# A change to a kernel

A Trainium2 kernel in raw Bass. Each change is traced through the code before it is run; then its result is given, and at the end why.

## The inputs

From the reference program:

~~~python
D_MODEL = 1024
BATCH = 1
SEQ = 1024
DEPTH = 2
DEC_BATCH = 8
DEC_SEQ = 1
PAST_LEN = 256
PAGE_SIZE = 128
N_A_LAYERS = DEPTH // 2
N_B_LAYERS = DEPTH - N_A_LAYERS
GROUP_SIZE = 16
N_GROUPS = D_MODEL // GROUP_SIZE
STATE_DIM = 64
N_HEADS = 8
HEAD_DIM = D_MODEL // N_HEADS // 2
ROT_DIM = HEAD_DIM // 4
ROPE_THETA = 500000.0
D_FF = ((8 * D_MODEL // 3 + 255) // 256) * 256
Q_BLOCK = 128
EPS = 1e-5
NEG = -1e30
kernel_name = "yoco_s5_diffattn_step"
~~~

The reference program's inputs, by name, type and shape:

~~~text
x_prompt: float32 [1, 1024, 1024]
x_sample: float32 [8, 1, 1024]
cache_k: float32 [20, 128, 8, 2, 64]
cache_v: float32 [20, 128, 8, 128]
state_ssm_re: float32 [1, 8, 64, 64]
state_ssm_im: float32 [1, 8, 64, 64]
page_table: int32 [8, 2]
mix_norm: float32 [2, 1024]
ffn_norm: float32 [2, 1024]
kv_norm: float32 [1024]
final_norm: float32 [1024]
ssm_a_re: float32 [1, 64, 64]
ssm_a_im: float32 [1, 64, 64]
ssm_log_dt: float32 [1, 64]
ssm_b_re: float32 [1, 64, 64, 16]
ssm_b_im: float32 [1, 64, 64, 16]
ssm_c_re: float32 [1, 64, 16, 64]
ssm_c_im: float32 [1, 64, 16, 64]
ssm_d: float32 [1, 1024]
glu_w_a: float32 [1, 1024, 1024]
glu_w_b: float32 [1, 1024, 1024]
w_q: float32 [1, 1024, 1024]
w_k: float32 [1024, 1024]
w_v: float32 [1024, 1024]
lambda_q1: float32 [1, 64]
lambda_k1: float32 [1, 64]
lambda_q2: float32 [1, 64]
lambda_k2: float32 [1, 64]
subln: float32 [1, 128]
w_o: float32 [1, 1024, 1024]
ffn_w_gate: float32 [2, 1024, 2816]
ffn_w_up: float32 [2, 1024, 2816]
ffn_w_down: float32 [2, 2816, 1024]
~~~

## The kernel

This version passes the check below. Parts that the changes do not touch are left out, as marked.

~~~python
import math
from contextlib import ExitStack
import numpy as np
import concourse.bass as bass
from concourse import mybir
F32 = mybir.dt.float32
F32R = mybir.dt.float32r
BF16 = mybir.dt.bfloat16
I32 = mybir.dt.int32
ALU = mybir.AluOpType
ACT = mybir.ActivationFunctionType
AXX = mybir.AxisListType.X
AXY = mybir.AxisListType.XY
ds = bass.ds
P = 128
DM = 1024
KT = DM // P
SEQ = 1024
NS = 8
T = SEQ + NS
NC = 3
CW = T // NC
TB = CW // 4
DFF = 2816
FT = DFF // P
NIT = FT // 2
NH = 8
HC = 16
HD = 64
ROT = 16
EPS = 1e-5
PAGE = 128
NPG = 2
NG = 64
ST = 64
L = 8
NB = SEQ // L
PAIRS = NG // 2
PARTS = 4
PP = PAIRS // PARTS
GP = NG // PARTS
KQ = KT // PARTS
NW = 9
NJ, NI = 16, 8
NN = NW + NJ + NI
BW = NS + NB
HW_ = NS + 1 + NB
UW = 2 * NS + NB
XCH = 8
LAM_INIT = 0.8 - 0.6 * math.exp(-0.3)
TWO_PI = 2.0 * math.pi
MAGIC = 12582912.0
# ... lines 53 to 56 left out
SIN_SCALE = 6.283185
PI_SCALE = 3.1415925
HALF_PI = 1.57079625
N_UNITS = 2 * KT + 2 * (3 * FT) + 3 * KT + KT
SEG1 = 108
U_GLU, U_FFN0 = 0, 2 * KT
U_KVQ = U_FFN0 + 3 * FT
U_O = U_KVQ + 3 * KT
U_FFN1 = U_O + KT
GL0, DN0, OP0 = 3, 8, 6
def build(nc, d):
    ctx = ExitStack()
    with ctx:
        top = [((nc.sbuf_base + 31) // 32) * 32]
        def place(name, shape, dt, at=None):
            size = int(np.prod(shape[1:])) * (2 if dt == BF16 else 4)
            size = (size + 31) // 32 * 32
            if at is None:
                at = top[0]
                top[0] += size
                return nc.alloc_sbuf_tensor_at(name, shape, dt, offset=at)
            off = at[0]
            at[0] += size
            assert at[0] <= at[1], (name, at)
            return nc.alloc_sbuf_tensor_at(name, shape, dt, offset=off)
        def sem(name):
            return ctx.enter_context(nc.semaphore(name))
        X_AT = top[0]
        X = place("X", [P, KT, T], F32)
        RAW_AT = top[0]
# ... lines 87 to 89 left out
        ident = place("ident", [P, P], F32)
# ... lines 91 to 111 left out
        kS = place("kS", [P, KT, NS], F32)
        vS = place("vS", [P, NH, NS], F32)
        dsc = place("dsc", [P, 16], F32)
        tmpd = place("tmpd", [P, 72], F32)
        ACT_AT = top[0]
        act_hi = place("act_hi", [P, KT, T], F32R)
        act_lo = place("act_lo", [P, KT, T], F32R)
        HID_AT = top[0]
        hid_hi = place("hid_hi", [P, 2, 2, T], F32R)
        hid_lo = place("hid_lo", [P, 2, 2, T], F32R)
        MISC_AT = top[0]
        END = nc.sbuf_usable_end
# ... lines 124 to 127 left out
        R = place("R", [P, T], F32, misc)
        gate = place("gate", [P, NC, CW], F32, misc)
        Z = nc.alloc_sbuf_tensor_at("Z", [P, KT, T], F32, offset=HID_AT)
        Y = nc.alloc_sbuf_tensor_at("Y", [P, KT, T], F32, offset=ACT_AT)
# ... lines 132 to 158 left out
        H = [place(f"H{i}", [P, 2, PP, HW_], F32, ra) for i in range(2)]
# ... lines 160 to 162 left out
        RT = place("RT", [P, PP, 2, P], F32, rb)
# ... lines 164 to 166 left out
        TM = place("TM", [P, PP, 2, P], F32, rb)
# ... lines 168 to 188 left out
        cosr = place("cosr", [P, T], F32, re_)
        sinr = place("sinr", [P, T], F32, re_)
        rf = [ACT_AT, HID_AT]
        kh = place("kh", [P, 2, 2, SEQ // 2], F32, rf)
        qd = place("qd", [P, 2, 2, SEQ], F32, rf)
        vT = nc.alloc_sbuf_tensor_at("vT", [P, 2, SEQ], F32, offset=RAW_AT)
        vtok = place("vtok", [P, 2, KT, P], F32, rf)
        prob = place("prob", [P, 2, 2, SEQ], F32, rf)
        wmix = place("wmix", [P, 2, SEQ], F32, rf)
        wT = place("wT", [P, 2, SEQ], F32, rf)
        O = nc.alloc_sbuf_tensor_at("O", [P, NH, KT, P], F32, offset=HID_AT)
        rq = [RAW_AT + 2 * 16384, RAW_AT + 2 * 16384 + 8192]
        osq = place("osq", [P, KT, P], F32, rq)
        sums = place("sums", [P, 2, NH * KT], F32, rq)
        esq = place("esq", [P, NH * KT], F32, rq)
        rg = [MISC_AT, END]
        kpg = place("kpg", [P, 2, DM], F32, rg)
        qb = place("qb", [P, 2, DM], F32, rg)
        stok = place("stok", [P, NPG, NS * HC], F32, rg)
        newl = place("newl", [P, NS, HC], F32, rg)
        p2 = place("p2", [P, 2 * P + 1], F32, rg)
        wtok = place("wtok", [P, 3, 64], F32, rg)
        wnew = place("wnew", [P, P], F32, rg)
        oS = nc.alloc_sbuf_tensor_at("oS", [P, NS, NH], F32, offset=HID_AT + NH * KT * P * 4)
        assert HID_AT + (NH * KT * P + NS * NH) * 4 <= MISC_AT
        oS2 = place("oS2", [P, NS, NH], F32, rg)
        qrow = place("qrow", [NS, HC, 8, 8], F32, rg)
        orow = qrow[:].rearrange("b c m j -> b (c m j)")
        wpad = nc.alloc_sbuf_tensor_at("wpad", [P, NPG, NS, NH, NS], F32, offset=RAW_AT + 8192)
        vpg = nc.alloc_sbuf_tensor_at("vpg", [P, 4, DM], F32, offset=MISC_AT)
        pair = [ctx.enter_context(nc.psum_tensor(f"pair{i}", [P, 1024], F32)) for i in range(4)]
        bank = [pair[i // 2][:, (i % 2) * 512:(i % 2) * 512 + 512] for i in range(8)]
        const0_in, const_in, b_loaded = sem("const0_in"), sem("const_in"), sem("b_loaded")
        x_in = [sem(f"x_in{n}") for n in range(NC)]
        w_in = [sem(f"w_in{r}") for r in range(4)]
        w_split, w_used = sem("w_split"), sem("w_used")
        w_hi_done = sem("w_hi_done")
        dve_chain, pool_chain, act_chain = sem("dve_chain"), sem("pool_chain"), sem("act_chain")
        nm_sq, nm_add, nm_ss, nm_std, nm_diag = sem("nm_sq"), sem("nm_add"), sem("nm_ss"), sem("nm_std"), sem("nm_diag")
        nm_bc, nm_r = sem("nm_bc"), sem("nm_r")
        at_tmp, at_hi, at_lo = sem("at_tmp"), sem("at_hi"), sem("at_lo")
        u_done = sem("u_done")
        xb_in = [sem(f"xb_in{j}") for j in range(XCH)]
        nb_sq, nb_ss, nb_std = sem("nb_sq"), sem("nb_ss"), sem("nb_std")
        s5_act = sem("s5_act")
        s5_pad = sem("s5_pad")
        s5_small = sem("s5_small")
        s5_zero = sem("s5_zero")
        s5_w, s5_g = sem("s5_w"), sem("s5_g")
        s5_sum, s5_sin, s5_sq, s5_cb, s5_sb = (sem(x) for x in ("s5_sum", "s5_sin", "s5_sq", "s5_cb", "s5_sb"))
        s5_bb, s5_bp = sem("s5_bb"), sem("s5_bp")
        s5_t, s5_rt, s5_k, s5_kc = (sem(x) for x in ("s5_t", "s5_rt", "s5_k", "s5_kc"))
        s5_v, s5_vs, s5_vsc, s5_h, s5_fin = (sem(x) for x in ("s5_v", "s5_vs", "s5_vsc", "s5_h", "s5_fin"))
        s5_y, s5_gelu = sem("s5_y"), sem("s5_gelu")
        s5_ti = sem("s5_ti")
# ... lines 244 to 265 left out
        op_ready, op_added = sem("op_ready"), sem("op_added")
        d_wp, d_row, d_ot = sem("d_wp"), sem("d_row"), sem("d_ot")
        on_r, on_p = sem("on_r"), sem("on_p")
        d_sc, d_hi, d_lo = sem("d_sc"), sem("d_hi"), sem("d_lo")
# ... lines 270 to 273 left out
        slots = [(tt % 4, tt in (0, 1, 2 * KT, 2 * KT + 1)) for tt in range(3 * KT)]
        n_out = [16 * sum(1 for s, r in slots if s == x and not r) for x in range(4)]
        def bc(ap, axis, shape):
            return ap.unsqueeze(axis).to_broadcast(shape)
        def by_bank(ap, w):
            return ap.rearrange("p (g b s) -> p g b s", g=2, s=64)[:, :, 0:w // 64]
        def by_key(ap):
            return ap.rearrange("p (b g s) -> p g b s", g=2, s=64)
        def cs(n):
            return slice(n * CW, (n + 1) * CW)
        def settle(eng):
            eng.sem_inc(passed, 1)
        class Chain:
            def __init__(self, eng, own, base=0, settle=False):
                self.eng, self.own, self.base, self.n, self.settle = eng, own, base, 0, settle
            def add(self, ins):
                self.n += 1
                ins.then_inc(self.own, 1)
            def sync(self):
                self.eng.wait_ge(self.own, self.base + self.n)
                if self.settle:
                    settle(self.eng)
            def step(self, ins):
                self.add(ins)
                self.sync()
        def attention_steps(eng, step):
            for v in range(NH * KT):
                step(v, v // KT, KT - 1 - v % KT)
        @block.sync
        def _(sp):
            def const(dst, src, late=1):
                n_const[late] += 16
                sp.dma_start(dst, src).then_inc(const_in if late else const0_in, 16)
# ... lines 307 to 310 left out
            for j in range(XCH):
# ... lines 312 to 314 left out
                if j == 0:
                    const(blk1[:], d["c_blk"])
                    const(ident[:], d["c_ident"])
                    const(negid[:], d["c_negid"])
                    const(d32[:], d["s_d"])
# ... lines 320 to 370 left out
            def load_units(first, last):
                with sp.Fori(0, (last - first) // 4) as b:
                    for r in range(4):
                        sp.wait_ge(w_split, b * 4 + (first + r - 3))
                        sp.dma_start(w_raw[:, r, :],
                                     d["w"][ds(b * 4 + (first + r), 1)].rearrange("o p n -> (o p) n")
                                     ).then_inc(w_in[r], 16)
# ... lines 378 to 385 left out
            def load_head(h, par):
                for g in range(2):
                    rows = slice(64 * g, 64 * g + 64)
                    for c in range(2):
                        sp.dma_start(kh[rows, par, 1 - c, :].rearrange("p (b s) -> p b s", s=64),
                                     k_v[ds(h * 2 + c, 1), :, 0:SEQ].rearrange("o p (b g s) -> (o p) b g s", g=2, s=64)[:, :, g]
                                     ).then_inc(hd_in[par], 16)
                        sp.dma_start(qd[rows, par, 1 - c, :],
                                     q_v[ds(h * 2 + c, 1), :, 0:SEQ].rearrange("o p t -> (o p) t")
                                     ).then_inc(hd_in[par], 16)
                sp.dma_start(vT[:, par, :], d["vt"][ds(h, 1), :, 0:SEQ].rearrange("o e t -> (o e) t")
                             ).then_inc(hd_in[par], 16)
            def load_keys(b, par):
                sp.wait_ge(d_red, b * 2 + 1)
                sp.dma_start(qb[:, par, :], d["qrow"][ds(b, 1), :].to_broadcast([P, DM])
                             ).then_inc(kpg_in[0], 16)
                for j in range(NPG):
                    page = sp.value_load(ptab[0:1, ds(b * 2 + j, 1)], min_val=0, max_val=d["n_pages"] - 1)
                    sp.dma_start(kpg[:, j, :], d["cache_k"][ds(page, 1)].rearrange("o p n -> (o p) n")
                                 ).then_inc(kpg_in[j], 16)
            for par in range(2):
                load_head(par, par)
            sp.wait_ge(d_qrow, 1)
            sp.dma_start(d["qrow"], qrow[:].rearrange("b c m j -> b (c m j)")).then_inc(d_qout, 16)
            sp.wait_ge(d_qout, 16)
            with sp.Fori(0, NH // 2 - 1) as hh:
# ... lines 412 to 418 left out
            def load_values(b, par):
                for j in range(NPG):
                    page = sp.value_load(ptab[0:1, ds(b * 2 + j, 1)], min_val=0, max_val=d["n_pages"] - 1)
                    sp.dma_start(vpg[:, 2 * par + j, :], d["cache_v"][ds(page, 1)].rearrange("o p n -> (o p) n")
                                 ).then_inc(vpg_in[2 * par + j], 16)
            def load_unit(u):
                sp.dma_start(w_raw[:, u % 4, :], d["w"][u]).then_inc(w_in[u % 4], 16)
            for par in range(2):
                load_values(par, par)
            sp.wait_ge(a_vt, NH)
            load_unit(SEG1)
            load_unit(SEG1 + 1)
# ... lines 431 to 446 left out
            def split(u, r, q, first):
                pool.wait_ge(w_in[r], q * 16 + 16)
                if not first:
                    pool.wait_ge(w_used, u - 2)
                    settle(pool)
                g.tensor_copy(w_hi[:, r, :], w_raw[:, r, :]).then_inc(w_hi_done, 1)
                pool.wait_ge(w_hi_done, u + 1)
                settle(pool)
                g.tensor_tensor(w_lo[:, r, :], w_raw[:, r, :], w_hi[:, r, :].bitcast(F32), ALU.subtract
                                ).then_inc(w_split, 1)
            def split_units(first, last):
                with pool.Fori(first // 4, last // 4) as b:
                    for r in range(4):
                        split(b * 4 + r, r, b, False)
# ... lines 461 to 486 left out
        def _(act):
            a = nc.scalar
            def square(v, i, k, n):
                if v or i >= 3:
                    act.wait_ge(nm_add, i + (24 * v - 2))
                a.activation(sq[:, n if v == 1 else i % 3, :], X[:, k, cs(n)], ACT.Square).then_inc(nm_sq, 1)
            def root(v, n):
                act.wait_ge(nm_ss, 3 * v + n + 1)
                a.activation(std[0:TB, n, :], bank[7][0:TB, 4 * n:4 * n + 4], ACT.Sqrt,
                             scale=1.0 / DM, bias=eps_t[0:TB, :]).then_inc(nm_std, 1)
            def row(v, n):
                act.wait_ge(nm_bc, 3 * v + n + 1)
                a.activation(R[:, cs(n)], bank[6][:, 0:CW], ACT.Copy).then_inc(nm_r, 1)
            def high(w, first, last):
                for i in range(first, last):
                    n, k = i // KT, i % KT
                    act.wait_ge(at_tmp, 24 * w + i + 1)
                    a.activation(act_hi[:, k, cs(n)], tmp[:, i % 4, :], ACT.Copy).then_inc(at_hi, 1)
            def norm_after(v, w, chunk):
                chunk(0)
# ... lines 507 to 535 left out
            def tables(q):
                CB, SB = CBs[q % 2], SBs[q % 2]
# ... lines 538 to 549 left out
            def padded(q):
                act.wait_ge(s5_bb, q + 1)
                if q == 0:
                    act.wait_ge(s5_pad, 1)
                if q >= 2:
                    act.wait_ge(s5_k, 2 * (q - 1))
                for g2 in range(2):
                    rows = slice(64 * g2, 64 * g2 + 64)
                    last = a.activation(bpad[rows, q % 2, :, :, g2, :], bbar[rows, q % 2, 0:2], ACT.Copy)
                last.then_inc(s5_bp, 1)
            def turned(q):
                if q:
                    act.wait_ge(s5_vs, q)
                for r in range(4):
                    act.wait_ge(s5_t, 4 * q + r + 1)
                    a.activation(RT[:, 2 * r:2 * r + 2, :, :].rearrange("p a c n -> p (a c n)"),
                                 bank[4 + r], ACT.Copy).then_inc(s5_rt, 1)
            def samples(q):
                act.wait_ge(s5_vs, q + 1)
                if q >= 2:
                    act.wait_ge(s5_h, 2 * (q - 1))
                a.activation(vsb[:, q % 2].rearrange("p a x b -> p (a x b)"), bank[7][:, 0:2 * PP * NS], ACT.Copy
                             ).then_inc(s5_vsc, 1)
            def kernel_out(q):
                if q:
                    act.wait_ge(t_in, 256 * q)
                for r in range(2):
                    act.wait_ge(s5_k, 2 * q + r + 1)
                    a.activation(Kc[:, 4 * r:4 * r + 4, :].rearrange("p a n -> p (a n)"), bank[4 + r][0:32, :], ACT.Copy
                                 ).then_inc(s5_kc, 1)
            def gelu(q):
                if q:
                    act.wait_ge(z_out, 144 * q)
                for r in range(8):
                    act.wait_ge(s5_y, 8 * q + r + 1)
                    a.activation(zblk[:].rearrange("p (a y) n -> p a y n", y=2)[:, 2 * (r // 2):2 * (r // 2) + 2, r % 2, :],
                                 bank[4 + r % 4][:, 0:2 * BW].rearrange("p (a n) -> p a n", a=2),
                                 ACT.Gelu_apprx_tanh).then_inc(s5_gelu, 1)
# ... lines 588 to 604 left out
            for k in range(KT):
                act.wait_ge(z_in[max(k // 2 - 1, 0)], 16)
                a.activation(act_hi[:, k, 0:SEQ].rearrange("p (b s) -> p b s", s=L),
                             Z[:, k, 0:SEQ].rearrange("p (s b) -> p b s", s=L), ACT.Copy)
                a.activation(act_hi[:, k, SEQ:T], Z[:, k, SEQ:T], ACT.Copy).then_inc(z_hi, 1)
            def glu(m, n):
                act.wait_ge(gl_ready, m * 3 + (n + 1))
                a.activation(gate[:, n, :], bank[2 * n + 1][:, 0:CW], ACT.Sigmoid).then_inc(gl_sig, 1)
                act.wait_ge(gl_done, m * 3 + (GL0 + n + 1))
                act.wait_ge(nm_add, m * 3 + (24 + n - 2))
                settle(act)
                a.activation(sq[:, n, :], X[:, ds(m, 1), cs(n)].rearrange("p o t -> p (o t)"), ACT.Square
                             ).then_inc(nm_sq, 1)
# ... lines 618 to 620 left out
            def ffn_gate(f, tile, base):
                t = tile % 2
                par = (tile // 2) % 2
                for n in range(NC):
                    i = base + (3 * tile + n)
                    act.wait_ge(gu_ready, i + 1)
                    a.activation(gate[:, n, :], bank[2 * n][:, 0:CW], ACT.Silu).then_inc(gu_silu, 1)
                    act.wait_ge(hid_tmp, i + 1)
                    a.activation(hid_hi[:, par, t, cs(n)], tmp[:, n, :], ACT.Copy).then_inc(hid_hi_s, 1)
            def ffn(f):
                for t in range(2):
                    ffn_gate(f, t, 66 * f)
                with act.Fori(0, (NIT - 1) // 2) as b:
                    for t in range(4):
                        ffn_gate(f, t + 2, b * 12 + 66 * f)
# ... lines 636 to 660 left out
            def rows_of(x):
                return x.rearrange("a m j t -> m a j t")
            for tt in range(3 * KT):
                if tt % 2 == 0:
# ... lines 665 to 669 left out
                    for n in range(NC):
                        act.wait_ge(kv_ready, 3 * p + n + 1)
                        for x in range(2):
                            a.activation(stage[:, slots[tt + x][0], cs(n)], bank[2 * n + x][:, 0:CW], ACT.Copy,
                                         scale=HD ** -0.5 if tt >= 2 * KT else 1.0).then_inc(kv_evicted, 1)
                        if p == KT - 1:
# ... lines 676 to 678 left out
                if not rot:
                    act.wait_ge(kv_evicted, 6 * (tt // 2) + 6)
                    act.dma_start(which[m], stage[:, slot, :]).then_inc(kv_out[slot], 16)
                    seen[slot] += 16
                if m == 2 and tt // KT != 1:
                    act.wait_ge(kv_roped, 1 + tt // (2 * KT))
                    for x in range(2):
                        act.dma_start(which[x], roped[:, x, :]).then_inc(rope_out, 16)
            act.wait_ge(d_qt, 1)
            a.activation(qrow[:].rearrange("b c m j -> b m c j"),
                         pair[3][0:NS, :].rearrange("b (m c j) -> b m c j", m=8, c=HC), ACT.Copy
                         ).then_inc(d_qrow, 1)
            act.wait_ge(lam_done, 1)
            a.activation(lamt[:, 2:4], lamt[:, 0:2], ACT.Exp).then_inc(act_chain, 1)
            def v_rows(h, par):
                act.wait_ge(a_vt, h + 1)
                a.activation(vtok[:, par].rearrange("p b e -> p (b e)"), pair[2][:], ACT.Copy).then_inc(a_v, 1)
            def evict(v):
                act.wait_ge(a_tr, v + 1)
                if v >= 2:
                    act.wait_ge(a_o, v - 1)
                n = (KT - v % KT) * P
                a.activation(wT[:, v % 2, 0:n], pair[2][:, 0:n], ACT.Copy).then_inc(a_wt, 1)
            def out(v):
                act.wait_ge(a_o, v + 1)
                a.activation(O[:, v // KT, KT - 1 - v % KT, :], bank[6 + v % 2][:, 0:P], ACT.Copy).then_inc(a_oc, 1)
            def out_squares(h):
                act.wait_ge(a_oc, KT * h + KT)
                if h:
                    act.wait_ge(a_rd, h)
                a.activation(osq[:], O[:, h], ACT.Square).then_inc(a_sq, 1)
            def step(v, h, i):
                w = (i + 1) * 64
                at = KT * h + i
                for x in range(2):
                    act.wait_ge(a_max, v * 2 + (x + 1))
                    if v >= 2:
                        act.wait_ge(a_mix, v - 1)
                    a.activation(by_key(prob[:, v % 2, x, 0:2 * w]), by_bank(pair[x][:], w), ACT.Exp, bias=nmx[:, v % 2, x:x + 1],
                                 accum_out=sums[:, x, at:at + 1]).then_inc(a_exp, 1)
                if v >= 2:
                    evict(v - 2)
                if v % KT == KT - 1 and h + 1 < NH:
                    v_rows(h + 1, (h + 1) % 2)
                if v >= 3:
                    out(v - 3)
                if h and v % KT == 2:
                    out_squares(h - 1)
                if v == 53:
                    rms(0, 48, 1)
            def rms(first, last, summed):
                act.wait_ge(on_sum, summed)
                a.activation(orst[:, first:last], oss[:, first:last], ACT.Sqrt).then_inc(on_std, 1)
            v_rows(0, 0)
            attention_steps(act, step)
            evict(62)
            evict(63)
            for v in (61, 62, 63):
                out(v)
            out_squares(NH - 1)
            act.wait_ge(d_s2, 1)
            a.activation(p2[:], bank[4][:, 0:2 * P + 1], ACT.Exp, bias=dsc[:, 0:1], accum_out=dsc[:, 1:2]
                         ).then_inc(d_p2, 1)
            def head_high(h):
                act.wait_ge(on_tr, h + 1)
                a.activation(act_hi[:, h, 0:SEQ], pair[h % 2][:], ACT.Copy, scale=gsub[:]).then_inc(on_hi, 1)
            head_high(0)
            act.wait_ge(d_w, 1)
            a.activation(wtok[:].rearrange("p a b -> p (a b)"), bank[5][:, 0:192], ACT.Copy).then_inc(d_wc, 1)
            head_high(1)
            rms(48, 64, 2)
            for h in range(2, NH):
                head_high(h)
            act.wait_ge(d_o, NS)
            a.activation(orow, pair[2][0:NS, :], ACT.Copy).then_inc(d_row, 1)
            act.wait_ge(d_ssq, 1)
            a.activation(oS2[:].rearrange("p b h -> p (b h)"), bank[7][:, 0:64], ACT.Sqrt, scale=1.0 / P,
                         bias=eps_t[:]).then_inc(d_rs, 1)
            act.wait_ge(d_fin, 1)
            a.activation(act_hi[:, :, SEQ:T].rearrange("p h b -> p b h"), oS[:], ACT.Copy).then_inc(d_hi, 1)
            def squares_of_pair(p, n):
                for x in range(2):
                    act.wait_ge(op_added, OP0 + 6 * p + 2 * n + x + 1)
                    square(3, 6 * p + 2 * n + x, 2 * p + x, n)
            for p in range(KT // 2 - 1):
                for n in range(NC):
                    squares_of_pair(p, n)
            norm_after(3, 3, lambda n: squares_of_pair(KT // 2 - 1, n))
            ffn(1)
            norm_after_down(1, 4, 0)
        @block.vector
        def _(dve):
            v_ = nc.vector
            def tt(out, a, b, op):
                return v_.tensor_tensor(out, a, b, op)
            def add_square(v, i, n, wait=None):
                dve.wait_ge(nm_sq, i + (24 * v + 1))
                if wait is not None:
                    dve.wait_ge(nm_add, wait)
                slot = n if v == 1 else i % 3
                tt(acc[:, n, :], acc[:, n, :], sq[:, slot, :], ALU.add).then_inc(nm_add, 1)
            def clear_sums(v):
                if v:
                    dve.wait_ge(nm_ss, 3 * v)
                c.step(v_.memset(acc[:], 0.0))
            def diagonal(v, n):
                dve.wait_ge(nm_std, 3 * v + n + 1)
                c.step(v_.reciprocal(rstd[0:TB, n, :], std[0:TB, n, :]))
                if v or n:
                    dve.wait_ge(nm_bc, 3 * v + n)
                for j in range(4):
                    last = v_.tensor_scalar(diag[:, j, :], ident[0:TB, 0:TB], rstd[0:TB, n, j:j + 1],
                                            None, ALU.mult)
                last.then_inc(nm_diag, 1)
            def scaled(out, k, n, g, sl=None, view=lambda x: x):
                cols = cs(n) if sl is None else sl
                return v_.scalar_tensor_tensor(out, view(X[:, k, cols]), gains[:, g, k:k + 1], view(R[:, cols]),
                                               ALU.mult, ALU.mult)
            def normalise(v, w, g, first, last):
                def low(i):
                    dve.wait_ge(at_hi, 24 * w + i + 1)
                    n, k = i // KT, i % KT
                    tt(act_lo[:, k, cs(n)], tmp[:, i % 4, :], act_hi[:, k, cs(n)].bitcast(F32), ALU.subtract
                       ).then_inc(at_lo, 1)
# ... lines 803 to 813 left out
            def norm_after(v, w, g, chunk):
                chunk(0)
                diagonal(v, 0)
                chunk(1)
                normalise(v, w, g, 0, 4)
                diagonal(v, 1)
                normalise(v, w, g, 4, 8)
                chunk(2)
                normalise(v, w, g, 8, 16)
                diagonal(v, 2)
                normalise(v, w, g, 16, 24)
# ... lines 825 to 827 left out
                def square(q):
                    add_square(v, q, q // 8, i0 + q if q % 8 else None)
# ... lines 830 to 904 left out
            def angles(q):
                pr = slice(q * PP, q * PP + PP)
                if q >= 2:
                    dve.wait_ge(s5_h, 2 * (q - 1))
                tt(CBs[q % 2][:], bc(sinT[:, pr, NW + NJ:NN], 3, S4), bc(sinT[:, pr, NW:NW + NJ], 2, S4), ALU.add
                   ).then_inc(s5_sum, 1)
            def sines(q):
                SB = SBs[q % 2]
                dve.wait_ge(s5_cb, q + 1)
                v_.scalar_tensor_tensor(SB[:], SB[:], 2.0, CBt[:], ALU.mult, ALU.mult).then_inc(s5_sb, 1)
# ... lines 915 to 949 left out
            def states(q):
                pr, Hq = slice(q * PP, q * PP + PP), H[q % 2]
                CB, SB = CBs[q % 2], SBs[q % 2]
# ... lines 953 to 996 left out
            def inputs(q):
                tt(ublk[q][:], ublk[q][:], bc(Rb[:], 1, [P, GP, UW]), ALU.mult).then_inc(u_done, 1)
# ... lines 999 to 1046 left out
            def glu(m, n, last=False):
                dve.wait_ge(gl_sig, m * 3 + (n + 1))
                if last and n == 2:
                    dve.wait_ge(at_lo, KT)
                tt(tmp[:, n, :], bank[2 * n][:, 0:CW], gate[:, n, :], ALU.mult).then_inc(gl_mul, 1)
                dve.wait_ge(gl_mul, m * 3 + (n + 1))
                x = X[:, ds(m, 1), cs(n)].rearrange("p o t -> p (o t)")
                tt(x, x, tmp[:, n, :], ALU.add).then_inc(gl_done, 1)
                dve.wait_ge(nm_add, m * 3 + (24 + n - 2))
                add_square(1, m * 3 + n, n)
# ... lines 1057 to 1062 left out
            def hidden(tile, base):
                for n in range(NC):
                    i = base + (3 * tile + n)
                    if tile:
                        dve.wait_ge(hid_lo_s, i - 2)
                    dve.wait_ge(gu_silu, i + 1)
                    tt(tmp[:, n, :], gate[:, n, :], bank[2 * n + 1][:, 0:CW], ALU.mult).then_inc(hid_tmp, 1)
                    dve.wait_ge(hid_hi_s, i + 1)
                    h = (slice(None), (tile // 2) % 2, tile % 2, cs(n))
                    tt(hid_lo[h], tmp[:, n, :], hid_hi[h].bitcast(F32), ALU.subtract).then_inc(hid_lo_s, 1)
            def down(base):
                for q in range(24):
                    dve.wait_ge(dn_ready, base + (q + 1))
                    x = X[:, q % 8, cs(q // 8)]
                    tt(x, x, bank[(6 + q) % 8][:, 0:CW], ALU.add).then_inc(dn_added, 1)
            def ffn(f, v, normal):
                hidden(0, 66 * f)
                hidden(1, 66 * f)
                with dve.Fori(0, (NIT - 1) // 2) as b:
                    for half in range(2):
                        hidden(2 + 2 * half, b * 12 + 66 * f)
                        hidden(3 + 2 * half, b * 12 + 66 * f)
                        down(b * 48 + (24 * half + 264 * f))
                norm_after_down(f, v, normal)
# ... lines 1087 to 1116 left out
            def row_max(v, x):
                dve.wait_ge(a_s, v * 2 + (x + 1))
                w = (KT - v % KT) * 64
                v_.tensor_reduce(nmx[:, v % 2, x:x + 1], pair[x].rearrange("p (g n) -> p g n", g=2)[:, :, 0:w], axis=AXY, op=ALU.max,
                                 negate=True).then_inc(a_max, 1)
            def out_sums(h):
                dve.wait_ge(a_sq, h + 1)
                v_.reduce_sum(oss[:, KT * h:KT * h + KT], osq[:], axis=AXX).then_inc(a_rd, 1)
            def mean_squares(first, last):
                dve.wait_ge(a_rd, last // KT)
                c.step(v_.scalar_tensor_tensor(esq[:, first:last], sums[:, 1, first:last], EPS, sums[:, 1, first:last],
                                               ALU.mult, ALU.mult))
                v_.scalar_tensor_tensor(oss[:, first:last], oss[:, first:last], 1.0 / P, esq[:, first:last], ALU.mult, ALU.add
                                        ).then_inc(on_sum, 1)
            def key_sums(b, j):
                dve.wait_ge(d_mul, b * 2 + (j + 1))
                v_.reduce_sum(stok[:, j, ds(b * HC, HC)], kpg[:, j, :].rearrange("p (c d) -> p c d", d=HD),
                              axis=AXX).then_inc(d_red, 1)
            def step(v, h, i):
                w = (i + 1) * 64
                at = KT * h + i
                if v + 1 < NH * KT:
                    row_max(v + 1, 0)
                dve.wait_ge(a_exp, v * 2 + 1)
                v_.reciprocal(rho[:, v % 2, :], sums[:, 0, at:at + 1]).then_inc(a_rho, 1)
                if v + 1 < NH * KT:
                    row_max(v + 1, 1)
                dve.wait_ge(a_exp, v * 2 + 2)
                dve.wait_ge(a_rho, v * 2 + 1)
                v_.scalar_tensor_tensor(rho[:, v % 2, :], sums[:, 1, at:at + 1], neglam, rho[:, v % 2, :],
                                        ALU.mult, ALU.mult).then_inc(a_rho, 1)
                dve.wait_ge(a_rho, v * 2 + 2)
                if v >= 2:
                    dve.wait_ge(a_tr, v - 1)
                v_.scalar_tensor_tensor(wmix[:, v % 2, 0:2 * w], prob[:, v % 2, 0, 0:2 * w], rho[:, v % 2, :],
                                        prob[:, v % 2, 1, 0:2 * w], ALU.mult, ALU.add).then_inc(a_mix, 1)
                if v % KT in (5, 6) and h + 1 < NH:
                    key_sums(h, v % KT - 5)
                if v in (58, 59):
                    key_sums(NS - 1, v - 58)
                if h and v % KT == 3:
                    out_sums(h - 1)
                if v == 52:
                    mean_squares(0, 48)
                if v == 54:
                    dve.wait_ge(on_std, 1)
                    v_.reciprocal(orst[:, 0:48], orst[:, 0:48]).then_inc(on_r, 1)
            row_max(0, 0)
            row_max(0, 1)
            attention_steps(dve, step)
            out_sums(NH - 1)
            mean_squares(48, 64)
            dve.wait_ge(d_smp, 24)
# ... lines 1170 to 1176 left out
            dve.wait_ge(d_p2, 1)
            c.add(v_.reciprocal(dsc[:, 3:4], dsc[:, 1:2]))
            c.step(v_.scalar_tensor_tensor(dsc[:, 4:5], evenodd[:, 1:2], neglam, evenodd[:, 0:1], ALU.mult, ALU.add))
            c.step(tt(dsc[:, 5:6], dsc[:, 3:4], dsc[:, 4:5], ALU.mult))
            c.step(v_.tensor_scalar(p2[:], p2[:], dsc[:, 5:6], None, ALU.mult))
            v_.tensor_scalar(wnew[:], ones[:], p2[:, 2 * P:2 * P + 1], None, ALU.mult).then_inc(d_p2n, 1)
            def head_low(h):
                dve.wait_ge(on_hi, h + 1)
                v_.scalar_tensor_tensor(act_lo[:, h, 0:SEQ], pair[h % 2][:], gsub[:],
                                        act_hi[:, h, 0:SEQ].bitcast(F32), ALU.mult, ALU.subtract).then_inc(on_lo, 1)
            head_low(0)
            dve.wait_ge(d_wc, 1)
            for j in range(NPG):
                W5 = [P, NS, NH, NS]
                last = tt(wpad[:, j], bc(wtok[:, j, :].rearrange("p (b h) -> p b h", b=NS), 3, W5),
                          bc(eye8[:].rearrange("p (b m) -> p b m", b=NS), 2, W5), ALU.mult)
            last.then_inc(d_wp, 1)
            head_low(1)
            dve.wait_ge(on_std, 2)
            c.step(v_.reciprocal(orst[:, 48:64], orst[:, 48:64]))
            for h in (6, 7):
                tt(O[:, h], O[:, h], bc(orst[:, 8 * h:8 * h + 8], 2, [P, KT, P]), ALU.mult).then_inc(on_w, 1)
            for h in range(2, NH):
                head_low(h)
            c.step(tt(oS[:], vS[:].rearrange("p h b -> p b h"),
                      wtok[:, 2, :].rearrange("p (b h) -> p b h", b=NS), ALU.mult))
            dve.wait_ge(d_ot, 1)
            c.step(tt(oS[:], oS[:], bank[6][:, 0:64].rearrange("p (h b) -> p b h", b=NS), ALU.add))
            tt(oS2[:], oS[:], oS[:], ALU.mult).then_inc(d_sq, 1)
            dve.wait_ge(d_rs, 1)
            c.step(v_.reciprocal(oS2[:], oS2[:]))
            c.step(tt(oS[:], oS[:], oS2[:], ALU.mult))
            v_.tensor_scalar(oS[:], oS[:], gsub[:], None, ALU.mult).then_inc(d_fin, 1)
            dve.wait_ge(d_hi, 1)
            tt(act_lo[:, :, SEQ:T].rearrange("p h b -> p b h"), oS[:],
               act_hi[:, :, SEQ:T].bitcast(F32).rearrange("p h b -> p b h"), ALU.subtract).then_inc(d_lo, 1)
            clear_sums(3)
            def out_pair(p, n):
                dve.wait_ge(op_ready, 3 * p + n + 1)
                for x in range(2):
                    o = X[:, 2 * p + x, cs(n)]
                    tt(o, o, bank[2 * n + x][:, 0:CW], ALU.add).then_inc(op_added, 1)
                for x in range(2):
                    i = 6 * p + 2 * n + x
                    dve.wait_ge(nm_add, 72 + i)
                    add_square(3, i, n)
            for p in range(KT // 2 - 1):
                for n in range(NC):
                    out_pair(p, n)
            norm_after(3, 3, 3, lambda n: out_pair(KT // 2 - 1, n))
            def final(first, last):
                for i in range(first, last):
                    n, k = i // KT, i % KT
                    dve.wait_ge(nm_r, 3 * 4 + n + 1)
                    scaled(Y[:, k, cs(n)], k, n, 5).then_inc(y_done, 1)
            ffn(1, 4, final)
        @block.tensor
        def _(pe):
            t_ = nc.tensor
            def mm(out, lhsT, rhs, start, stop):
                return t_.matmul(out, lhsT, rhs, start=start, stop=stop)
            def sums(v, n, items):
                pe.wait_ge(nm_add, 24 * v + items)
                if v or n:
                    pe.wait_ge(nm_std, 3 * v + n)
                for j in range(4):
                    last = mm(bank[7][0:TB, 4 * n + j:4 * n + j + 1], acc[:, n, j * TB:(j + 1) * TB],
                              ones[:, 0:1], True, True)
                last.then_inc(nm_ss, 1)
            def spread(v, n):
                pe.wait_ge(nm_diag, 3 * v + n + 1)
                if v or n:
                    pe.wait_ge(nm_r, 3 * v + n)
                for j in range(4):
                    last = mm(bank[6][:, j * TB:(j + 1) * TB], ones[0:TB, :], diag[:, j, :], True, True)
                last.then_inc(nm_bc, 1)
            def norm_beside(v, items):
                return ({(1, 0): lambda: sums(v, 0, items[0]), (1, 1): lambda: spread(v, 0),
                         (2, 0): lambda: sums(v, 1, items[1]), (2, 1): lambda: spread(v, 1)},
                        {(0, 0): lambda: sums(v, 2, 24), (0, 1): lambda: spread(v, 2)})
            def dense(out, slot, n, rhs_hi, rhs_lo, first=False):
                for k in range(KT):
                    wh, wl = (w[:, slot, k * P:(k + 1) * P] for w in (w_hi, w_lo))
                    ah, al = rhs_hi[:, k, cs(n)], rhs_lo[:, k, cs(n)]
                    ins = mm(out, wh, ah, k == 0, False)
                    if first and k == 0:
                        ins.then_inc(w_used, 1)
                    mm(out, wh, al, False, False)
                    last = mm(out, wl, ah, False, k == KT - 1)
                return last
            def pair_of_units(n, u, ready, beside={}, release=True):
                last = dense(bank[2 * n][:, 0:CW], u % 4, n, act_hi, act_lo, n == 0 and release)
                if n == NC - 1:
                    last.then_inc(w_used, 1)
                if (n, 0) in beside:
                    beside[n, 0]()
                dense(bank[2 * n + 1][:, 0:CW], (u + 1) % 4, n, act_hi, act_lo).then_inc(ready, 1)
                if (n, 1) in beside:
                    beside[n, 1]()
            pe.wait_ge(const0_in, n_const[0])
            pe.wait_ge(const_in, n_const[1])
            for j in range(XCH):
                pe.wait_ge(nb_sq, j + 1)
                for g in range(GP // 2):
                    last = mm(bank[6][:, 0:UW], blk1[:], sqb[:, j % 2, g, :], j == 0 and g == 0,
                              j == XCH - 1 and g == GP // 2 - 1)
                last.then_inc(nb_ss, 1)
            def inputs(q):
# ... lines 1285 to 1292 left out
                for r in range(4):
                    for x in range(4):
                        out = bank[4 + r][:, x * P:(x + 1) * P]
                        w0, w1 = (W[:, 2 * r + x // 2].rearrange("p n h -> p (n h)") for W in W_p[2 * (x % 2):2 * (x % 2) + 2])
                        mm(out, w0, ident[:], True, False)
                        last = mm(out, w1, ident[:] if x % 2 else negid[:], False, True)
                    last.then_inc(s5_t, 1)
                pe.wait_ge(u_done, q + 1)
# ... lines 1301 to 1370 left out
            def glu(i, half, beside={}):
                pe.wait_ge(w_split, i * 4 + (2 * half + 2))
                for n in range(NC):
                    pe.wait_ge(gl_done, i * 6 + (GL0 + 3 * half - 3 + n + 1))
                    pair_of_units(n, 2 * half, gl_ready, beside)
# ... lines 1376 to 1383 left out
                def gate_up(b, u, tile, spare, beside={}):
                    pe.wait_ge(w_split, b * 12 + (u + 2))
                    for n in range(NC):
                        if tile == 0:
                            pe.wait_ge(at_lo, 24 * w + 8 * n + 8)
                        else:
                            pe.wait_ge(hid_tmp, b * 12 + (hb + 3 * tile - 3 + n + 1))
                        if spare is not None:
                            pe.wait_ge(dn_added, b * 48 + (db + spare(n)))
                        pair_of_units(n, u, gu_ready, beside)
                def down(b, u, i):
                    pe.wait_ge(w_split, b * 12 + (u + 2))
                    for q in range(24):
                        n, j = q // 8, q % 8
                        if j == 0:
                            pe.wait_ge(hid_lo_s, b * 12 + (hb + 6 * i + 3 + n + 1))
                        if q >= 8:
                            pe.wait_ge(dn_added, b * 48 + (db + 24 * i + q - 7))
                        elif q >= 2:
                            pe.wait_ge(hid_tmp, b * 12 + (hb + 3 * (2 * i + 3) + (q - 2) // 2 + 1))
                        down_tile(bank[(6 + q) % 8][:, 0:CW], u, i, q)
# ... lines 1405 to 1443 left out
            def projections(b, x, w=0, beside={}):
                pe.wait_ge(w_split, b * 4 + (U_KVQ + x + 2))
                for n in range(NC):
                    if w:
                        pe.wait_ge(at_lo, 24 * w + 8 * n + 8)
                    if x >= 2:
                        pe.wait_ge(kv_evicted, b * 12 + (3 * (x - 2) + 2 * n + 2))
                    pair_of_units(n, U_KVQ + x, kv_ready, beside)
# ... lines 1452 to 1459 left out
            for m in range(KT):
                last = t_.transpose(pair[3][0:NS, m * P:(m + 1) * P], qS[:, m, :], ident[:])
                if m == 0:
                    last.then_inc(w_used, 1)
            last.then_inc(d_qt, 1)
            def values(h):
                pe.wait_ge(hd_in[h % 2], 144 * (h // 2 + 1))
                if h:
                    pe.wait_ge(a_wt, KT * h - 2)
                for kb in range(KT):
                    last = t_.transpose(pair[2][:, kb * P:(kb + 1) * P], vT[:, h % 2, kb * P:(kb + 1) * P], ident[:])
                last.then_inc(a_vt, 1)
            def scores(v, x):
# ... lines 1473 to 1479 left out
                for g in range(2):
                    rows = slice(64 * g, 64 * g + 64)
                    mm(bank[2 * x + g][:, 0:w], qd[rows, par, x, i * P:(i + 1) * P], kh[rows, par, x, 0:w], True, False)
                for g in range(2):
                    rows = slice(64 * g, 64 * g + 64)
                    last = mm(bank[2 * x + g][:, w - 64:w], identb[rows, :], maskb[rows, :], False, True)
                last.then_inc(a_s, 1)
            def outputs(v):
                h, i = v // KT, KT - 1 - v % KT
                pe.wait_ge(a_wt, v + 1)
                pe.wait_ge(a_v, h + 1)
                if v >= 2:
                    pe.wait_ge(a_oc, v - 1)
                for kb in range(i + 1):
                    last = mm(bank[6 + v % 2][:, 0:P], wT[:, v % 2, kb * P:(kb + 1) * P],
                              vtok[:, h % 2, kb, :], kb == 0, kb == i)
                last.then_inc(a_o, 1)
            def turn(v, vrows):
                pe.wait_ge(a_mix, v + 1)
                if v:
                    pe.wait_ge(a_wt, v)
                pe.wait_ge(a_v, vrows)
                for kb in range(KT - v % KT):
                    last = t_.transpose(pair[2][:, kb * P:(kb + 1) * P], wmix[:, v % 2, kb * P:(kb + 1) * P],
                                        ident[:])
                last.then_inc(a_tr, 1)
            def step(v, h, i):
                if v + 1 < NH * KT:
                    scores(v + 1, 0)
                    scores(v + 1, 1)
                turned = v % KT == KT - 1 and h + 1 < NH
                if turned:
                    values(h + 1)
                if v >= 1:
                    turn(v - 1, h + (2 if turned else 1))
                if v >= 2:
                    outputs(v - 2)
            pe.wait_ge(kv_evicted, 9 * KT)
            values(0)
            scores(0, 0)
            scores(0, 1)
            pe.wait_ge(d_qrow, 1)
            attention_steps(pe, step)
            turn(63, NH)
            outputs(62)
            outputs(63)
            pe.wait_ge(d_red, 2 * NS + 1)
            pe.wait_ge(d_new, 1)
            for j in range(NPG):
                t_.transpose(bank[4][:, j * P:(j + 1) * P], stok[:, j, :], ident[:])
            mm(bank[4][:, 2 * P:2 * P + 1], newl[:].rearrange("p b c -> p (b c)"), ones[:, 0:1], True, True
               ).then_inc(d_sc, 1)
            def head(h):
                if h < 6:
                    pe.wait_ge(on_p, h + 1)
                else:
                    pe.wait_ge(on_w, h - 5)
                if h >= 2:
                    pe.wait_ge(on_lo, h - 1)
                for i in range(KT):
                    last = t_.transpose(pair[h % 2][:, i * P:(i + 1) * P], O[:, h, i, :], ident[:])
                last.then_inc(on_tr, 1)
            def sample_values(b):
                for j in range(NPG):
                    pe.wait_ge(vpg_in[2 * (b % 2) + j], 16 * (b // 2) + 16)
                    for h in range(NH):
                        last = mm(pair[2][0:NS, h * P:(h + 1) * P], wpad[:, j, b, h, :],
                                  vpg[:, 2 * (b % 2) + j, h * P:(h + 1) * P],
                                  b == 0 and j == 0 and h % 4 == 0, b == NS - 1 and j == NPG - 1 and h % 4 == 3)
                last.then_inc(d_o, 1)
            head(0)
            head(1)
            pe.wait_ge(d_p2n, 1)
            for j in range(NPG):
                mm(bank[5][:, j * 64:(j + 1) * 64], p2[:, j * P:(j + 1) * P], pairsel[:], True, True)
            mm(bank[5][:, 128:192], wnew[:], pairsel[:], True, True).then_inc(d_w, 1)
            pe.wait_ge(d_wp, 1)
            for b in range(NS):
                sample_values(b)
                if b + 2 < NH:
                    head(b + 2)
            pe.wait_ge(d_row, 1)
            for h in range(NH):
                last = t_.transpose(bank[6][:, h * NS:(h + 1) * NS], orow[:, h * P:(h + 1) * P], ident[0:NS, 0:NS])
            last.then_inc(d_ot, 1)
            pe.wait_ge(d_sq, 1)
            mm(bank[7][:, 0:64], ones[:], oS2[:].rearrange("p b h -> p (b h)"), True, True).then_inc(d_ssq, 1)
            pe.wait_ge(on_lo, NH)
            pe.wait_ge(d_lo, 1)
            last_chunks, first_chunks = norm_beside(3, (20, 22))
            for p in range(KT // 2):
                pe.wait_ge(w_split, U_O + 2 * p + 2)
                for n in range(NC):
                    pe.wait_ge(op_added, OP0 + 6 * (p - 1) + 2 * n + 2)
                    pair_of_units(n, U_O + 2 * p, op_ready, last_chunks if p == KT // 2 - 1 else {}, p > 0)
            ffn(1, 3, first_chunks, 4)
            sums(4, 2, 24)
            spread(4, 2)
def constants():
    f = np.float32
    nvec = np.concatenate([np.arange(NW), L * np.arange(NJ), L * NJ * np.arange(NI)]).astype(f)
    p = np.arange(P)
    inv = (f(500000.0) ** (-np.arange(0, ROT, 2, dtype=f) / f(ROT))).astype(f)
    pos = np.concatenate([np.arange(SEQ), np.full(NS, NPG * PAGE)]).astype(f)
    ang = (pos[None, :] * inv[:, None]).astype(f).astype(np.float64)
    rows = p % 8
    r64, k64 = (p % 64)[:, None], np.arange(64)[None, :]
    return {
        "c_nvec": np.tile(nvec, (P, 1)),
        "c_ones": np.ones((P, P), f),
        "c_ident": np.eye(P, dtype=f),
        "c_blk": (p[:, None] // 16 == p[None, :] // 16).astype(f),
        "c_negid": -np.eye(P, dtype=f),
        "c_delta": np.tile(np.eye(16, dtype=f), (2, 1)),
        "c_identb": np.where(p[:, None] == P - 1, p[None, :] < 64, p[:, None] == p[None, :]).astype(f).astype(mybir.dt.np(BF16)),
        "c_maskb": np.where((k64 > r64) | (p[:, None] == P - 1), f(-1e30), f(0)).astype(mybir.dt.np(BF16)),
        "c_sel": (p[:, None] // 8 == np.arange(HC)[None, :]).astype(f),
        "c_pairsel": (((p // HC) * NH + (p % HC) // 2)[:, None] == np.arange(64)[None, :]).astype(f),
        "c_evenodd": np.stack([p % 2 == 0, p % 2 == 1], 1).astype(f),
        "c_eye8": np.tile(np.eye(NS, dtype=f).reshape(1, 64), (P, 1)),
# ... lines 1600 to 1603 left out
    def tiles(w):
        return w.reshape(KT, P, -1, P).transpose(2, 1, 0, 3).reshape(-1, P, DM)
    def by_rotation(w):
        return w.reshape(DM, HC, 8, 8).transpose(0, 2, 1, 3).reshape(DM, DM)
    def ffn(i):
        g, u, dn = tiles(gate[i]), tiles(up[i]), down[i].reshape(FT, P, DM)
        out = [g[0], u[0], g[1], u[1]]
        for it in range(NIT):
            if it + 1 < NIT:
                t = 2 * it + 2
                out += [g[t], u[t], g[t + 1], u[t + 1]]
            out += [dn[2 * it], dn[2 * it + 1]]
        return out
# ... lines 1617 to 1621 left out
def kernel(x_prompt, x_sample, cache_k, cache_v, state_ssm_re, state_ssm_im, page_table,
# ... lines 1623 to 1628 left out
    def np_(x):
        return np.asarray(x)
    def by_state(x):
        x = x.reshape((PAIRS, P) + x.shape[2:])
        return np.moveaxis(x, 1, 0)
    def by_pair(x):
        return x.reshape(PAIRS, 32).T
    def by_block(prompt, sample):
        rows = np.zeros((L, 16, NG, UW), np.float32)
        rows[0, :, :, 0:NS] = sample.reshape(NS, NG, 16).transpose(2, 1, 0)
        rows[L - 1, :, :, NS:2 * NS] = rows[0, :, :, 0:NS]
        rows[..., 2 * NS:] = prompt.reshape(NB, L, NG, 16)[:, ::-1].transpose(1, 3, 2, 0)
        return rows.reshape(P, NG, UW)
    are, aim, ldt = np_(ssm_a_re)[0], np_(ssm_a_im)[0], np_(ssm_log_dt)[0]
    arrays = {
# ... lines 1644 to 1655 left out
        "subln": np_(subln)[0][:, None],
        "page_table": np_(page_table).reshape(1, NS * NPG),
        "cache_k": np_(cache_k).reshape(-1, PAGE, DM),
        "cache_v": np_(cache_v).reshape(-1, PAGE, DM),
# ... lines 1660 to 1669 left out
    for name, a in arrays.items():
        feed[name] = np.ascontiguousarray(a)
        d[name] = nc.dram_tensor(name, a.shape, mybir.dt.from_np(a.dtype), kind="ExternalInput").ap()
    for name, shape in outs.items():
        d[name] = nc.dram_tensor(name, shape, F32, kind="ExternalOutput").ap()
    for name, shape in scratch.items():
        d[name] = nc.dram_tensor(name, shape, F32, kind="Internal").ap()
# ... lines 1677 to 1681 left out
    def states(x, n):
        return x.reshape(P, PAIRS, n).transpose(2, 1, 0).reshape(1, n, NG, ST)
# ... lines 1684 to 1687 left out
~~~

## The check

Each version is built for the chip and then run in the instruction-level simulator with its race detector on. The run must end, and the outputs must be finite and agree with the reference within bounds. A version can fail by a data race, a semaphore race, a deadlock, NaN or inf, wrong values, a read of memory that it has not written, or a refusal by the build. The simulator fills memory that was never written with NaN and refuses most reads of bytes that still belong to an earlier tile. The race detector takes semaphore waits and drains, with what follows from them, as order. Queue order serves between TensorE's matmuls and transposes, except in the row-tile case below; on another engine it does not order a compute instruction's write after an earlier compute instruction's read, whatever the distance. It also counts as data races, when nothing orders them, two engines on one PSUM bank and 32-partition quadrant, reads included; two matmuls from different row tiles of one tiling mode into one bank and quadrant; and two Pool instructions in which different Q7 cores both read or both write the same 16 partitions, the cores being counted from each operand's start partition. A wait on an engine's compute instruction covers its earlier compute instructions. Most reads of SBUF or PSUM bytes last written under another tensor's name are refused, padding included.

## Change 1, to the kernel above

~~~diff
--- before.py
+++ after.py
@@ -213,7 +213,7 @@
         assert HID_AT + (NH * KT * P + NS * NH) * 4 <= MISC_AT
         oS2 = place("oS2", [P, NS, NH], F32, rg)
         qrow = place("qrow", [NS, HC, 8, 8], F32, rg)
-        orow = qrow[:].rearrange("b c m j -> b (c m j)")
+        orow = stok[:].rearrange("p j s -> p (j s)")
         wpad = nc.alloc_sbuf_tensor_at("wpad", [P, NPG, NS, NH, NS], F32, offset=RAW_AT + 8192)
         vpg = nc.alloc_sbuf_tensor_at("vpg", [P, 4, DM], F32, offset=MISC_AT)
         pair = [ctx.enter_context(nc.psum_tensor(f"pair{i}", [P, 1024], F32)) for i in range(4)]
@@ -750,7 +750,9 @@
             for h in range(2, NH):
                 head_high(h)
             act.wait_ge(d_o, NS)
-            a.activation(orow, pair[2][0:NS, :], ACT.Copy).then_inc(d_row, 1)
+            for g in range(0, P, 32):
+                last = a.activation(orow[g:g + NS, :], pair[2][g:g + NS, 0:2 * P], ACT.Copy)
+            last.then_inc(d_row, 1)
             act.wait_ge(d_ssq, 1)
             a.activation(oS2[:].rearrange("p b h -> p (b h)"), bank[7][:, 0:64], ACT.Sqrt, scale=1.0 / P,
                          bias=eps_t[:]).then_inc(d_rs, 1)
@@ -1201,7 +1203,9 @@
             c.step(tt(oS[:], vS[:].rearrange("p h b -> p b h"),
                       wtok[:, 2, :].rearrange("p (b h) -> p b h", b=NS), ALU.mult))
             dve.wait_ge(d_ot, 1)
-            c.step(tt(oS[:], oS[:], bank[6][:, 0:64].rearrange("p (h b) -> p b h", b=NS), ALU.add))
+            for g in range(4):
+                c.add(tt(oS[:, :, g:NH:4], oS[:, :, g:NH:4], bank[4 + g][:, 0:2 * NS].rearrange("p (h b) -> p b h", b=NS), ALU.add))
+            c.sync()
             tt(oS2[:], oS[:], oS[:], ALU.mult).then_inc(d_sq, 1)
             dve.wait_ge(d_rs, 1)
             c.step(v_.reciprocal(oS2[:], oS2[:]))
@@ -1543,9 +1547,10 @@
                 for j in range(NPG):
                     pe.wait_ge(vpg_in[2 * (b % 2) + j], 16 * (b // 2) + 16)
                     for h in range(NH):
-                        last = mm(pair[2][0:NS, h * P:(h + 1) * P], wpad[:, j, b, h, :],
+                        g, c = 32 * (h % 4), (h // 4) * P
+                        last = mm(pair[2][g:g + NS, c:c + P], wpad[:, j, b, h, :],
                                   vpg[:, 2 * (b % 2) + j, h * P:(h + 1) * P],
-                                  b == 0 and j == 0 and h % 4 == 0, b == NS - 1 and j == NPG - 1 and h % 4 == 3)
+                                  b == 0 and j == 0 and h < 4, b == NS - 1 and j == NPG - 1 and h >= 4)
                 last.then_inc(d_o, 1)
             head(0)
             head(1)
@@ -1560,7 +1565,9 @@
                     head(b + 2)
             pe.wait_ge(d_row, 1)
             for h in range(NH):
-                last = t_.transpose(bank[6][:, h * NS:(h + 1) * NS], orow[:, h * P:(h + 1) * P], ident[0:NS, 0:NS])
+                g, c = 32 * (h % 4), (h // 4) * P
+                last = t_.transpose(bank[4 + h % 4][:, h // 4 * NS:(h // 4 + 1) * NS], orow[g:g + NS, c:c + P],
+                                    ident[g:g + NS, g:g + NS])
             last.then_inc(d_ot, 1)
             pe.wait_ge(d_sq, 1)
             mm(bank[7][:, 0:64], ones[:], oS2[:].rearrange("p b h -> p (b h)"), True, True).then_inc(d_ssq, 1)
~~~

### Trace

1. The diff, hunk by hunk.
- Hunk 1: `orow` moves from a view of `qrow` ([8, 1024]) to a view of `stok` ([128, 2·128] = [128, 256]).
- Hunk 2 (ScalarE): one copy becomes four, `orow[g:g+8, :]` from `pair[2][g:g+8, 0:256]`, g = 0, 32, 64, 96; `d_row` rides on the last.
- Hunk 3 (VectorE): one add from `bank[6]` becomes four, `oS[:, :, g:8:4]` plus `bank[4+g][:, 0:16]`, counted on chain `c`.
- Hunk 4 (TensorE, `sample_values`): head h goes to partitions 32·(h%4), columns (h//4)·128 of `pair[2]`; start and stop flags change.
- Hunk 5 (TensorE): the transposes read `orow[g:g+8, c:c+128]` and `ident[g:g+8, g:g+8]` and write `bank[4 + h%4]`; `d_ot` unchanged.

2. Accumulation flags in `sample_values`. All outputs lie in columns 0:256 of `pair[2]`, which is bank 4. For b=0, j=0: h=0..3 write quadrants 0..3, columns 0:128, with start. h=4..7 write quadrants 0..3, columns 128:256, without start. The Trainium skill, "PSUM — Partial Sum Buffer", states that a first matmul clears the written-bits of its whole bank on the quadrants it writes only, and that a later matmul overwrites where the bit is clear. Does h=1's start wipe h=0's bits? It writes quadrant 1 alone, so it does not. h=4 finds columns 128:256 of quadrant 0 cleared by h=0 and overwrites the old `d_sc` transposes there. From j=1 on, through b=3 and up to b=7, j=1, no start occurs and all eight add. The interleaved `head(b+2)` writes `pair[0]` or `pair[1]`, banks 0 to 3. Only h≥4 carry stop, as only h=3 and h=7 did before; that page gives the last flag no effect on hardware. Each head sums 16 products, as before.

3. Are these matmuls a row-tile conflict? `wpad[:, j, b, h, :]` is [128, 8] and `vpg[...]` is [128, 128]; both start at partition 0 with K=128, so there is one row tile. The outputs start at 0, 32, 64, 96, which are legal column positions and distinct quadrants. Heads h and h+4 share a quadrant but also the tile, so queue order serves.

4. Bank 4 against its earlier reader. ScalarE reads `bank[4][:, 0:257]` on all four quadrants and increments `d_p2`. VectorE does `dve.wait_ge(d_p2, 1)`, later increments `d_p2n` and `d_wp`; TensorE waits on `d_p2n` ≥ 1 and `d_wp` ≥ 1 before `sample_values(0)`. The writes to quadrants 1 to 3 are new, and this chain covers them. Bank 5 is no longer written by `sample_values`.

5. Writes into `stok` through `orow`. The tensor name stays `stok`, so the later reads are under the name that wrote them. Earlier writers are `key_sums` on VectorE, all counted by `d_red`, and TensorE waits `d_red` ≥ 17. Earlier readers are the two transposes into bank 4, followed by the matmul that increments `d_sc`; they precede the matmuls that increment `d_o` on TensorE, and `act.wait_ge(d_o, NS)` covers earlier instructions of that engine. VectorE lines 1170 to 1176 are left out; they stand before the increment of `d_wp`, which `d_o` follows, so any access there is ordered as well.

6. Does the value DMA overlap `stok`? `vpg` starts at `MISC_AT` and spans 4·1024·4 = 16384 bytes. In region `rg`, `kpg` takes 8192 bytes and `qb` 8192, so `stok` begins at offset 16384 and spans 1024 bytes. The ranges touch and do not overlap. `oS2` lies further on, after `newl`, `p2`, `wtok` and `wnew`.

7. The four ScalarE copies. Each has input and output [8, 256] fp32 at the same start partition, 0, 32, 64 or 96, PSUM to SBUF. All bytes read were written by step 2: partitions g..g+7, columns 0:256. The destinations are disjoint partitions, so the copies need no order among themselves. The neighbour before, `head_high(7)`, reads `pair[1]` and writes `act_hi`; the neighbour after writes `oS2`. `d_row` sits on the fourth copy, and the check lets a wait on it cover the first three. While ScalarE reads bank 4, TensorE is held at `pe.wait_ge(d_row, 1)` and VectorE's `head_low` reads banks 0 to 3.

8. The transposes, by hand. h=0: rows 0:8, columns 0:128, to bank 4 columns 0:8. h=1: rows 32:40 to bank 5. h=2: rows 64:72 to bank 6. h=3: rows 96:104 to bank 7. h=4: rows 0:8, columns 128:256, to bank 4 columns 8:16. h=7: rows 96:104 to bank 7 columns 8:16. The Trainium skill, "TensorE: Matmul & The Clock Gate", requires the row position to match the operands' start partition at 0/32/64/96; `orow[g:…]` and `ident[g:g+8, g:g+8]` both start at g, and that diagonal block is an 8×8 identity. Do two row tiles share a bank? Row tile h%4 writes only bank 4 + h%4, so each bank has one row tile within this loop.

9. Row tiles against earlier TensorE writes to banks 4 to 7, where queue order alone may not serve.
- Bank 4: `sample_values`, ordered by `d_o` → ScalarE → `d_row`.
- Bank 5: the `pairsel` matmuls (`d_w`) and ScalarE's copy to `wtok`; that copy precedes the `d_row` instruction on ScalarE.
- Banks 6 and 7: `outputs(62)`, `outputs(63)`, read by `out(62)`, `out(63)` on ScalarE after `a_o` waits, again before `d_row`.
The single wait on `d_row` closes all four banks.

10. The VectorE adds. `oS[:, :, g:8:4]` is [128, 8, 2] with heads g and g+4. `bank[4+g][:, 0:16]` as "(h b)" puts column h'·8+b at [b, h'], and step 8 placed head g+4h' at columns h'·8..h'·8+8. The mapping agrees. Each add has one PSUM input and touches its own elements of `oS`; the preceding `c.step` orders the product that wrote `oS`, and `dve.wait_ge(d_ot, 1)` covers all eight transposes. `c.add` four times and `c.sync()` wait for `base + n`, so later counts on `c` shift together. The construction of `c` is left out; no printed wait names `dve_chain` with a fixed number. ScalarE is held at `d_ssq` during these reads.

11. Later writers of banks 4 to 7. `mm(bank[7][:, 0:64], ones, oS2)` waits on `d_sq`, incremented after `c.sync()`, so the new read of bank 7 and the row-tile-3 writes are finished. It starts its group, so leftover bits do not matter. `pair_of_units` writes banks 4 and 5 for n=2 after `pe.wait_ge(d_lo, 1)`, later on VectorE than the adds. `sums` and `spread` on banks 7 and 6 come later still.

12. Forecast. No unordered access, uncovered read or index mismatch turned up, and semaphore totals of `d_o`, `d_row`, `d_ot` are unchanged. The riskiest new access is the set of transposes from four row tiles into banks 4 to 7; it is closed by `bank[4 + h % 4]`, which gives each row tile its own bank, and by `pe.wait_ge(d_row, 1)`. The version should pass.

Verdict before the run: it passes the check (chance of passing: 77 in 100).

### Result

The version passed the check. It also gave the right result on a Trainium2 chip.

## Why change 1 passed

A near version failed with a data race:

~~~text
PsumBankConflict: PSUM bank conflict (core 0): PE WRITE(pair3) and the earlier PE WRITE(pair3) both use PSUM bank 6, partitions 0-31, and nothing orders them: the earlier instruction is PE instruction #9775 and engine PE is only synchronized with PE instructions through #9774. PSUM collision: two Tensor Engine matmuls from different row tiles (stationary operands at SBUF partitions 0 and 32, tiling mode 32x128) write the same PSUM bank quadrant (partitions 0-127 and 0-127) without ordering. The PE array runs different row tiles of one tiling mode concurrently; on trn2 this is NRT error 1004 (PSUM_COLLISION) at 4 or more fp32 columns per matmul and silently wrong sums at 1-2 columns.
[cut]
~~~

From that version to this one:

~~~diff
--- before.py
+++ after.py
@@ -1204,5 +1204,7 @@
                       wtok[:, 2, :].rearrange("p (b h) -> p b h", b=NS), ALU.mult))
             dve.wait_ge(d_ot, 1)
-            c.step(tt(oS[:], oS[:], bank[6][:, 0:64].rearrange("p (h b) -> p b h", b=NS), ALU.add))
+            for g in range(4):
+                c.add(tt(oS[:, :, g:NH:4], oS[:, :, g:NH:4], bank[4 + g][:, 0:2 * NS].rearrange("p (h b) -> p b h", b=NS), ALU.add))
+            c.sync()
             tt(oS2[:], oS[:], oS[:], ALU.mult).then_inc(d_sq, 1)
             dve.wait_ge(d_rs, 1)
@@ -1565,5 +1567,6 @@
             for h in range(NH):
                 g, c = 32 * (h % 4), (h // 4) * P
-                last = t_.transpose(bank[6][:, h * NS:(h + 1) * NS], orow[g:g + NS, c:c + P], ident[g:g + NS, g:g + NS])
+                last = t_.transpose(bank[4 + h % 4][:, h // 4 * NS:(h // 4 + 1) * NS], orow[g:g + NS, c:c + P],
+                                    ident[g:g + NS, g:g + NS])
             last.then_inc(d_ot, 1)
             pe.wait_ge(d_sq, 1)
~~~

The most fragile place is the loop of eight transposes after `pe.wait_ge(d_row, 1)`. With `orow[g:g + NS, c:c + P]` and `ident[g:g + NS, g:g + NS]` starting at partitions 0, 32, 64 and 96, they run on four row tiles. The deciding rule comes from the message and from the Trainium skill, "PSUM — Partial Sum Buffer", which agree: different row tiles of one tiling mode may not write one bank and quadrant unordered, and queue order does not order them.

The near version wrote all eight to `bank[6][:, h * NS:(h + 1) * NS]`. The message names bank 6 of `pair3` and stationary operands at partitions 0 and 32, likely h=0 (#9775) and h=1. Disjoint columns, 0:8 and 8:16, gave no protection. The original kernel wrote the same destination safely because `orow[:, h * P:(h + 1) * P]` and `ident[0:NS, 0:NS]` always started at partition 0, one row tile.

This version writes `bank[4 + h % 4]`, so heads h and h+4 share a bank only with their own row tile. The four adds read `bank[4 + g][:, 0:2 * NS]` into heads g and g+4, and `c.sync()` finishes them before `d_sq` releases the matmul into bank 7. The chip run also gave the right result.

The trace in hindsight. Step 8 decided it: it asked whether two row tiles share a bank and closed the question with `bank[4 + h % 4]`, the line whose absence failed the near version. Step 9 closed the earlier writers of banks 4 to 7 through `d_row`. Step 5 rested on left-out VectorE lines for further accesses to `stok`, and step 10 on the left-out construction of chain `c`; the pass settles both for this version. The chip run also bears out step 2, one start per quadrant of bank 4, and the operands at partition 96 in step 8.

To carry over. When a change spreads the SBUF operands of consecutive TensorE matmuls or transposes over start partitions 0, 32, 64 and 96, list the PSUM bank and quadrant that each row tile writes. Check that no two row tiles of one tiling mode share one without a semaphore wait or an explicit drain between them, even at disjoint columns.
